# A change to a kernel

A Trainium2 kernel in Tile for eight cores. Each change is traced through the code before it is run; then its result is given, and at the end why.

## The inputs

From the reference program:

~~~python
D_MODEL = 1024
BATCH = 1
SEQ = 128
DEPTH = 2
DEC_BATCH = 1
DEC_SEQ = 512
PAST_LEN = 128
GRID_W = 64
N_MIXERS = 2
N_ATTN_LAYERS = (DEPTH + 1) // 2
N_CHUNK_LAYERS = DEPTH // 2
N_HEADS = 8
Q_RANK = 512
KV_RANK = 256
QK_NOPE = 128
QK_ROPE = 64
QK_DIM = QK_NOPE + QK_ROPE
V_DIM = 128
ATTN_WIDTH = N_HEADS * V_DIM
ATTN_IN = Q_RANK + KV_RANK + QK_ROPE + ATTN_WIDTH
AXIS_ROPE = QK_ROPE // 2
ROPE_THETA = 10000.0
Q_BLOCK = 128
CHUNK = 128
MLP_GROUPS = 8
MLP_WIDTH = 2 * D_MODEL
MLP_IN = 3 * MLP_WIDTH
EPS = 1e-6
kernel_name = 'hybrid_mla_chunkmlp_diffusion_step'
_drawn_inputs = setup_float32
def setup_float32(seed: int = 0) -> dict:
    key = jax.random.key(0)
    ks = jax.random.split(key, 24)
    f32 = jnp.float32
    nrm = lambda k, shape, s: jax.random.normal(k, shape, f32) * s
    gain = lambda k, shape: 1.0 + 0.02 * jax.random.normal(k, shape, f32)
    D = D_MODEL
    return {
        'x_prompt': nrm(ks[0], (BATCH, SEQ, D), 1.0),
        'x_sample': nrm(ks[1], (DEC_BATCH, DEC_SEQ, D), 1.0),
        'cache_ckv': nrm(ks[2], (DEC_BATCH, N_ATTN_LAYERS, PAST_LEN, KV_RANK), 1.0),
        'cache_kpe': nrm(ks[3], (DEC_BATCH, N_ATTN_LAYERS, PAST_LEN, QK_ROPE), 1.0),
        'c': nrm(ks[4], (DEC_BATCH, D), 1.0),
        'c_ctx': nrm(ks[5], (D,), 1.0),
        'norm_g': gain(ks[6], (DEPTH, D)),
        'w_mod': nrm(ks[7], (DEPTH, D, 3 * D), 0.5 * D ** -0.5),
        'b_mod': nrm(ks[8], (DEPTH, 3 * D), 0.02),
        'attn_w_in': nrm(ks[9], (N_ATTN_LAYERS, D, ATTN_IN), D ** -0.5),
        'attn_q_norm_g': gain(ks[10], (N_ATTN_LAYERS, Q_RANK)),
        'attn_kv_norm_g': gain(ks[11], (N_ATTN_LAYERS, KV_RANK)),
        'attn_w_uq': nrm(ks[12], (N_ATTN_LAYERS, Q_RANK, N_HEADS * QK_DIM), Q_RANK ** -0.5),
        'attn_w_ukv': nrm(ks[13], (N_ATTN_LAYERS, KV_RANK, N_HEADS * (QK_NOPE + V_DIM)), KV_RANK ** -0.5),
        'attn_w_o': nrm(ks[14], (N_ATTN_LAYERS, ATTN_WIDTH, D), ATTN_WIDTH ** -0.5),
        'mlp_w_in': nrm(ks[15], (N_CHUNK_LAYERS, D, MLP_IN), D ** -0.5),
        'mlp_v_norm_g': gain(ks[16], (N_CHUNK_LAYERS, MLP_WIDTH)),
        'mlp_v_norm_b': nrm(ks[17], (N_CHUNK_LAYERS, MLP_WIDTH), 0.02),
        'mlp_w_s': nrm(ks[18], (N_CHUNK_LAYERS, MLP_GROUPS, CHUNK, CHUNK), CHUNK ** -0.5),
        'mlp_b_s': 1.0 + nrm(ks[19], (N_CHUNK_LAYERS, MLP_GROUPS, CHUNK), 0.02),
        'mlp_w_o': nrm(ks[20], (N_CHUNK_LAYERS, MLP_WIDTH, D), MLP_WIDTH ** -0.5),
        'final_norm_g': gain(ks[21], (D,)),
    }
def setup_float32(seed=0):
    import zlib
    import numpy as np
    out = dict(_drawn_inputs(seed))
    spreads = {}
    factors = {'cache_ckv': 8.0,
     'cache_kpe': 8.0,
     'norm_g': 2.801,
     'attn_q_norm_g': 8.0,
     'attn_kv_norm_g': 2.824,
     'mlp_v_norm_g': 34.06,
     'mlp_v_norm_b': 31.12,
     'mlp_b_s': 33.128,
     'final_norm_g': 7.346}
    for name, (base, spread) in spreads.items():
        noise = np.random.default_rng([zlib.crc32(name.encode()), seed]).standard_normal(out[name].shape)
        drawn = base * np.exp(spread * noise) if base else spread * noise
        out[name] = __import__('jax').numpy.asarray(drawn.astype(out[name].dtype))
    for name, factor in factors.items():
        out[name] = (out[name] * factor).astype(out[name].dtype)
    return out
def setup_inputs():
    return {k: jnp.asarray(v).astype(jnp.bfloat16) for k, v in setup_float32(0).items()}
~~~

## The kernel

This version passes the check below.

~~~python
import ml_dtypes
import numpy as np
import concourse.bass as bass
from concourse import mybir
G = [list(range(8))]
BF = mybir.dt.bfloat16
F32 = mybir.dt.float32
HF = mybir.dt.float16
ACT = mybir.ActivationFunctionType
ALU = mybir.AluOpType
AX = mybir.AxisListType
EPS = 1e-6
CORES = ("core_a", "core_b", "hbm")
def input_shard_spec():
    return {
        "x_prompt": (None, CORES, None),
        "x_sample": (None, CORES, None),
        "w_mod": (None, None, CORES),
        "b_mod": (None, CORES),
        "attn_w_ukv": (None, None, CORES),
        "mlp_v_norm_g": (None, CORES),
        "mlp_v_norm_b": (None, CORES),
        "mlp_w_s": (None, CORES, None, None),
        "mlp_b_s": (None, CORES, None),
    }
def _rope_table():
    inv = 1.0 / (10000.0 ** (np.arange(0, 32, 2, dtype=np.float32) / 32))
    tab = np.zeros((128, 8, 80), np.float32)
    tab[:64, :, :16] = 1.0
    for d in range(64):
        e, i = d % 32, d % 16
        for r in range(8):
            pos = np.full(64, r, np.float32) if d < 32 else np.arange(64, dtype=np.float32)
            ang = (pos * inv[i]).astype(np.float32)
            tab[d, r, 16:] = np.cos(ang)
            tab[64 + d, r, 16:] = -np.sin(ang) if e < 16 else np.sin(ang)
    return tab
def kernel(tc, ins, outs):
    nc = tc.nc
    with tc.sbuf_pool(name="sb", bufs=1) as sb, tc.sbuf_pool(name="wk", bufs=2) as wk, \
            tc.psum_pool(name="ps", bufs=4) as ps:
        E = mybir.EngineType
        with tc.manual_schedule(engines={E.PE, E.Activation, E.DVE, E.SP}):
            body(tc, nc, ins, outs, sb, wk, ps)
def body(tc, nc, ins, outs, sb, wk, ps):
    def T(shape, dt, name, tag=None):
        return sb.tile(shape, dt, name=name, tag=tag or name)
    def W(shape, dt, name):
        return wk.tile(shape, dt, name=name)
    def W3(shape, dt, name):
        return wk.tile(shape, dt, name=name, bufs=3)
    def P(shape, dt=F32):
        return ps.tile(shape, dt, name="pb", tag="pb")
    def P2(shape, dt=F32):
        return ps2.tile(shape, dt, name="pS", tag="pS")
    def warm(n):
        t = P([128, 512])
        for _ in range(n):
            nc.tensor.matmul(t[:], ones_1[:], wsrc[:])
    def gather(stream, *sends):
        with tc.collective(replica_groups=G, shared_outs=[s[0] for s in sends], sems=len(sends), stream=stream) as cc:
            for r, (dst, src, pattern, mode) in zip(cc.sems, sends):
                n = cc.remote_dma_broadcast_einops(dst, src, remote_sem=r, **{mode: pattern})
                cc.wait_inc(r, n, acquire=[dst])
    mm = nc.tensor.matmul
    V = nc.vector
    A = nc.scalar
    Q = nc.gpsimd
    S = nc.sync
    def after(later, earlier):
        tc.add_manual_dep(later.ins, earlier.ins.name,
                          mybir.DependencyInfo(mybir.DependencyClass.Sync, mybir.DependencyReason.DATA),
                          reason="load order")
        return later
    def rows(w, p=128):
        return w.rearrange("(j p) n -> p j n", p=p)
    tabn = _rope_table()
    bf = ml_dtypes.bfloat16
    cst = np.zeros((128, 256), np.float32)
    cst[:, :128] = np.eye(128)
    cst[:, 128:] = (np.arange(128)[:, None] % 64 == np.arange(128)[None, :] % 64)
    cst_d = nc.inline_tensor(cst.astype(bf), name="cst")
    tab_d = nc.inline_tensor(tabn, name="ropetab")
    eps = T([128, 1], F32, "eps")
    V.memset(eps[:], EPS)
    wsrc = T([128, 512], BF, "wsrc")
    V.memset(wsrc[:], 1.0)
    ones_1 = T([128, 128], BF, "ones_1")
    V.memset(ones_1[:], 1.0)
    lnsc = T([128, 1], F32, "lnsc")
    V.memset(lnsc[:], float(-0.5 * np.log(192.0)))
    cond = T([16, 128], BF, "cond")
    cs = T([128, 256], BF, "cs")
    x = T([80, 1024], BF, "x")
    vrA = T([22, 128], BF, "vrA")
    vrB = T([18, 128], BF, "vrB")
    S.dma_start(out=cond[0:8, :], in_=ins["c_ctx"].rearrange("(j p) -> j p", p=128))
    A.dma_start(out=cs[:], in_=cst_d[:])
    S.dma_start(out=cond[8:16, :], in_=ins["c"].rearrange("a (j p) -> (a j) p", p=128))
    A.dma_start(out=x[16:80, :], in_=ins["x_sample"][0])
    S.dma_start(out=vrA[16:22, :], in_=ins["b_mod"].rearrange("l (j p) -> (l j) p", p=128))
    A.dma_start(out=x[0:16, :], in_=ins["x_prompt"][0])
    wm0 = T([128, 8, 384], BF, "wm0")
    S.dma_start(out=wm0[:], in_=rows(ins["w_mod"][0]))
    A.dma_start(out=vrA[0:16, :], in_=ins["norm_g"].rearrange("l (j p) -> (l j) p", p=128))
    A.preload_act_table_set("natural_log_exp_and_others")
    win = rows(ins["attn_w_in"][0])
    wc = T([128, 8, 832], BF, "wc", "big13")
    S.dma_start(out=wc[:, :, 512:832], in_=win[:, :, 512:832])
    for r0, n, ap in ((0, 4, ins["attn_q_norm_g"]), (4, 2, ins["attn_kv_norm_g"]), (14, 2, ins["mlp_v_norm_g"]),
                      (16, 2, ins["mlp_v_norm_b"])):
        Q.dma_start(out=vrB[r0:r0 + n, :], in_=ap.rearrange("a (j p) -> (a j) p", p=128))
    Q.dma_start(out=vrB[6:14, :], in_=ins["final_norm_g"].rearrange("(j p) -> j p", p=128))
    pid = S.partition_id()
    ident = cs[:, 0:128]
    sel = cs[:, 128:256]
    identh = T([128, 128], HF, "identh")
    ones_q = T([128, 128], BF, "ones_q")
    V.memset(ones_q[:], 1.0 / 512)
    ones_kv = T([128, 128], BF, "ones_kv")
    V.memset(ones_kv[:], 1.0 / 256)
    ones_d = T([128, 128], BF, "ones_d")
    V.memset(ones_d[:], 1.0 / 1024)
    mhalf = T([128, 8], F32, "mhalf")
    V.memset(mhalf[:], -0.5)
    warm(4)
    pc = P([128, 16], BF)
    nc.tensor.transpose(pc[:], cond[:], ident[0:16, 0:16])
    cth = T([128, 16], F32, "cth")
    A.activation(cth[:], pc[:], ACT.Exp, scale=-1.0)
    V.tensor_scalar(cth[:], cth[:], 1.0, None, ALU.add)
    condT = T([128, 2, 8], HF, "condT")
    V.reciprocal(cth[:], cth[:])
    V.tensor_tensor(condT[:].rearrange("p a b -> p (a b)"), pc[:], cth[:], ALU.mult)
    V.tensor_copy(identh[:], ident)
    warm(8)
    vT = T([128, 40], F32, "vT")
    pvA = P([128, 22], BF)
    nc.tensor.transpose(pvA[:], vrA[:], ident[0:22, 0:22])
    V.tensor_copy(vT[:, 0:22], pvA[:])
    xsq = T([80, 1024], BF, "xsq", "x2k")
    xss = T([80, 1], F32, "xss")
    A.activation(xsq[:], x[:], ACT.Square, accum_out=xss[:])
    xrs = T([80, 1], F32, "xrs")
    A.activation(xrs[:], xss[:], ACT.Ln, scale=1.0 / 1024, bias=eps[0:80, :])
    A.activation(xrs[:], xrs[:], ACT.Exp, scale=-0.5)
    xn = T([80, 1024], HF, "xn")
    V.tensor_scalar(xn[:], x[:], xrs[:], None, ALU.mult)
    def modulation(w, brow, name, stream):
        pm = P([128, 3, 2])
        for b in range(3):
            for j in range(8):
                mm(pm[:, b, :], w[:, j, b * 128:(b + 1) * 128], condT[:, :, j], start=(j == 0), stop=(j == 7))
        ms = T([128, 3, 2], F32, name + "s")
        last = V.tensor_tensor(ms[:], pm[:], vT[:, brow:brow + 3].unsqueeze(2).broadcast_to([128, 3, 2]), ALU.add)
        M = T([128, 8, 6], F32, name)
        gather(stream, (M[:], ms[:].rearrange("p a b -> p (a b)"), "R p f -> S p R f", "repeat"))
        Mv = M[:].rearrange("p r (b c) -> p (r b) c", c=2)
        return Mv[:, 0:8, :], Mv[:, 8:16, :], Mv[:, 16:24, :], last
    sh0, sc0, g0, m0_sent = modulation(wm0, 16, "M0", "m0")
    warm(2)
    pxn = P([128, 8, 80], HF)
    for j in range(8):
        nc.tensor.transpose(pxn[:, j, :], xn[:, j * 128:(j + 1) * 128], identh[0:80, 0:80])
    xnT = T([128, 8, 80], HF, "xnT")
    V.tensor_copy(xnT[:], pxn[:])
    after(S.dma_start(out=wc[:, :, 0:512], in_=win[:, :, 0:512]), m0_sent)
    tab1 = T([128, 80], F32, "tab1")
    S.dma_start(out=tab1[:], in_=tab_d[:, bass.ds(pid, 1), :].rearrange("p r t -> p (r t)"))
    wuq = T([128, 4, 1536], BF, "wuq", "b12")
    for h in range(2):
        S.dma_start(out=wuq[:, :, 768 * h:768 * h + 768], in_=rows(ins["attn_w_uq"][0])[:, :, 768 * h:768 * h + 768])
    wukv = T([128, 2, 256], BF, "wukv")
    S.dma_start(out=wukv[:], in_=rows(ins["attn_w_ukv"][0]))
    cc_t = T([128, 256], BF, "cckv")
    S.dma_start(out=cc_t[:], in_=ins["cache_ckv"][0, 0])
    ck_t = T([128, 64], BF, "ckpe")
    S.dma_start(out=ck_t[:], in_=ins["cache_kpe"][0, 0])
    wm1 = T([128, 8, 384], BF, "wm1")
    S.dma_start(out=wm1[:], in_=rows(ins["w_mod"][1]))
    pvB = P([128, 18], BF)
    nc.tensor.transpose(pvB[:], vrB[:], ident[0:18, 0:18])
    V.tensor_copy(vT[:, 22:40], pvB[:])
    px = P([128, 8, 80], BF)
    for j in range(8):
        nc.tensor.transpose(px[:, j, :], x[:, j * 128:(j + 1) * 128], ident[0:80, 0:80])
    xT = T([128, 8, 80], F32, "xT")
    V.tensor_copy(xT[:], px[:])
    warm(8)
    A0 = T([128, 8, 2], F32, "A0")
    V.scalar_tensor_tensor(A0[:], sc0, 1.0, vT[:, 0:8].unsqueeze(2).broadcast_to([128, 8, 2]), ALU.add, ALU.mult)
    hT = T([128, 8, 80], HF, "hT")
    def span(c):
        return (0, 16) if c == 0 else (16, 80)
    shp = [128, 8, 16]
    V.tensor_tensor(hT[:, :, 0:16], xnT[:, :, 0:16], A0[:, :, 0:1].broadcast_to(shp), ALU.mult)
    V.tensor_tensor(hT[:, :, 0:16], hT[:, :, 0:16], sh0[:, :, 0:1].broadcast_to(shp), ALU.add)
    A0h = T([128, 2, 8], HF, "A0h")
    V.tensor_copy(A0h[:, 0, :], A0[:, :, 1])
    V.tensor_copy(A0h[:, 1, :], sh0[:, :, 1])
    for j in (0, 4):
        shp = [128, 4, 64]
        V.tensor_tensor(hT[:, j:j + 4, 16:80], xnT[:, j:j + 4, 16:80], A0h[:, 0, j:j + 4].unsqueeze(2).broadcast_to(shp), ALU.mult)
        V.tensor_tensor(hT[:, j:j + 4, 16:80], hT[:, j:j + 4, 16:80], A0h[:, 1, j:j + 4].unsqueeze(2).broadcast_to(shp), ALU.add)
    def rot(ap, s):
        return ap.rearrange("p j (h s i) -> p j h s i", h=2, s=2)[:, :, :, s, :]
    wk2 = T([128, 8, 128], BF, "wk2")
    Q.tensor_copy(wk2[:, :, 0:64], wc[:, :, 768:832])
    for s in range(2):
        Q.tensor_copy(rot(wk2[:, :, 64:128], s), rot(wc[:, :, 768:832], 1 - s))
    qg, kg, fg, vg_, vb_ = 22, 26, 28, 36, 38
    pq = P([128, 4, 80])
    for b in range(4):
        for j in range(8):
            mm(pq[:, b, :], wc[:, j, b * 128:(b + 1) * 128], hT[:, j, :], start=(j == 0), stop=(j == 7))
    pk = P([128, 3, 80])
    for b in range(3):
        for j in range(8):
            w = wc[:, j, (4 + b) * 128:(5 + b) * 128] if b < 2 else wk2[:, j, :]
            mm(pk[:, b, :], w, hT[:, j, :], start=(j == 0), stop=(j == 7))
    cqr = T([128, 4, 80], HF, "cqr")
    V.tensor_tensor(cqr[:], pq[:], vT[:, qg:qg + 4].unsqueeze(2).broadcast_to([128, 4, 80]), ALU.mult)
    csq = T([128, 6, 80], BF, "csq")
    A.activation(csq[:, 0:4, :], pq[:], ACT.Square)
    A.activation(csq[:, 4:6, :], pk[:, 0:2, :], ACT.Square)
    wq2 = T([128, 4, 8, 128], BF, "wq2")
    wuqh = wuq[:].rearrange("p j (h n) -> p j h n", h=8)
    for h in range(2):
        hh = slice(4 * h, 4 * h + 4)
        Q.tensor_copy(wq2[:, :, hh, 0:64], wuqh[:, :, hh, 128:192])
    for hd in range(8):
        for s in range(2):
            (V if hd < 6 else Q).tensor_copy(rot(wq2[:, :, hd, 64:128], s), rot(wuqh[:, :, hd, 128:192], 1 - s))
    crq = T([128, 2, 80], F32, "crq")
    crk = T([128, 80], F32, "crk")
    sQ = T([128, 8, 2, 80], HF, "sQ")
    pst0 = P([128, 80])
    for b in range(4):
        mm(pst0[:], ones_q[:], csq[:, b, :], start=(b == 0), stop=(b == 3))
    A.activation(crq[:, 0, :], pst0[:], ACT.Ln, bias=eps[:])
    A.activation(crq[:, 0, :], crq[:, 0, :], ACT.Exp, scale=-0.5, bias=lnsc[:])
    V.tensor_tensor(crq[:, 1, :], crq[:, 0, :], tab1[:], ALU.mult)
    def qup(h, b):
        pu = P([128, 4, 80])
        for i in range(4):
            for j in range(4):
                w = wuqh[:, j, 4 * h + i, 0:128] if b == 0 else wq2[:, j, 4 * h + i, :]
                mm(pu[:, i, :], w, cqr[:, j, :], start=(j == 0), stop=(j == 3))
        return pu
    def qev(h, b, pu):
        return V.tensor_tensor(sQ[:, 4 * h:4 * h + 4, b, :], pu[:], crq[:, b:b + 1, :].broadcast_to([128, 4, 80]), ALU.mult)
    pu00 = qup(0, 0)
    pst = P([128, 80])
    for b in range(2):
        mm(pst[:], ones_kv[:], csq[:, 4 + b, :], start=(b == 0), stop=(b == 1))
    A.activation(crk[:], pst[:], ACT.Ln, bias=eps[:])
    A.activation(crk[:], crk[:], ACT.Exp, scale=-0.5)
    csp = T([128, 3, 16], HF, "csp")
    css = T([128, 3, 64], HF, "css")
    V.tensor_tensor(css[:, 2, :], pk[:, 2, 16:80], tab1[:, 16:80], ALU.mult)
    for b in range(2):
        ck_sent = V.scalar_tensor_tensor(css[:, b, :], pk[:, b, 16:80], vT[:, kg + b:kg + b + 1], crk[:, 16:80], ALU.mult, ALU.mult)
    Ck = T([128, 3, 8, 64], HF, "Ck")
    gather("ck", (Ck[:], css[:], "R p b t -> S p b R t", "repeat"))
    qev(0, 0, pu00)
    V.tensor_tensor(csp[:, 2, :], pk[:, 2, 0:16], tab1[:, 0:16], ALU.mult)
    for b in range(2):
        V.scalar_tensor_tensor(csp[:, b, :], pk[:, b, 0:16], vT[:, kg + b:kg + b + 1], crk[:, 0:16], ALU.mult, ALU.mult)
    pu01 = qup(0, 1)
    qev(0, 1, pu01)
    pu10 = qup(1, 0)
    qev(1, 0, pu10)
    pu11 = qup(1, 1)
    q_sent = qev(1, 1, pu11)
    Qs = T([128, 2, 8, 64], HF, "Qs")
    gather("q", (Qs[:], sQ[:, :, :, 16:80], "R p S b t -> S p b R t", "rearrange"))
    Cp = T([128, 8, 48], HF, "Cp")
    gather("cp", (Cp[:], csp[:].rearrange("p a b -> p (a b)"), "R p f -> S p R f", "repeat"))
    Qp = T([128, 8, 2, 16], HF, "Qp")
    gather("qp", (Qp[:], sQ[:, :, :, 0:16], "R p S b t -> S p R b t", "rearrange"))
    wz = T([128, 8, 1024], BF, "wz", "big16")
    after(S.dma_start(out=wz[:, :, 0:512], in_=win[:, :, 832:1344]), q_sent)
    wo = T([128, 8, 1024], BF, "wo")
    wod = rows(ins["attn_w_o"][0])
    S.dma_start(out=wz[:, :, 512:1024], in_=win[:, :, 1344:1856])
    S.dma_start(out=wo[:, :, 0:512], in_=wod[:, :, 0:512])
    pcc = P([128, 3, 128], BF)
    nc.tensor.transpose(pcc[:, 0, :], cc_t[:, 0:128], ident)
    nc.tensor.transpose(pcc[:, 1, :], cc_t[:, 128:256], ident)
    nc.tensor.transpose(pcc[0:64, 2, :], ck_t[:], ident)
    cpT = T([128, 3, 128], BF, "cpT")
    A.copy(cpT[:, 0:2, :], pcc[:, 0:2, :])
    A.copy(cpT[0:64, 2, :], pcc[0:64, 2, :])
    knT = T([128, 512], HF, "knT")
    krT = T([128, 512], HF, "krT")
    vS = T([128, 4, 128], HF, "vS")
    pkp = P([128, 3, 128])
    for j in range(2):
        mm(pkp[:, 0, :], wukv[:, j, 0:128], cpT[:, j, :], start=(j == 0), stop=(j == 1))
    for j in range(2):
        mm(pkp[:, 1, :], cpT[:, j, :], wukv[:, j, 128:256], start=(j == 0), stop=(j == 1))
    mm(pkp[:, 2, :], sel[0:64, :], cpT[0:64, 2, :])
    cKV = T([128, 3, 128], HF, "cKV")
    A.copy(cKV[:], pkp[:])
    pKV = T([128, 3, 128], HF, "pKV")
    sz = T([128, 8, 80], HF, "sz")
    one = T([128, 1], F32, "one")
    V.memset(one[:], 1.0)
    def zmm():
        pz = P2([128, 8, 128])
        for b in range(8):
            for j in range(8):
                mm(pz[:, b, 0:80], wz[:, j, b * 128:(b + 1) * 128], hT[:, j, :], start=(j == 0), stop=(j == 7))
        return pz
    zth = T([128, 8, 80], F32, "zth", "f2560")
    def zexp(pz):
        A.activation(zth[:], pz[:, :, 0:80], ACT.Exp, scale=-1.0)
    def zfinish(pz):
        A.activation(zth[:], zth[:], ACT.Ln, bias=one[:])
        A.activation(zth[:], zth[:], ACT.Exp, scale=-1.0)
        V.tensor_tensor(sz[:], pz[:, :, 0:80], zth[:], ALU.mult)
    def ck(b):
        return Ck[:, b, :, :].rearrange("p r t -> p (r t)")
    pkr = P([128, 512])
    mm(pkr[:], sel, ck(2))
    A.copy(krT[:, 0:512], pkr[:])
    pkn = P([128, 512])
    for j in range(2):
        mm(pkn[:], wukv[:, j, 0:128], ck(j), start=(j == 0), stop=(j == 1))
    V.tensor_copy(knT[:, 0:512], pkn[:])
    Cpv = Cp[:].rearrange("p r (b t) -> p r b t", t=16)
    Cc = T([128, 3, 128], HF, "Cc")
    for b in range(3):
        Q.tensor_copy(Cc[:, b, :].rearrange("p (r t) -> p r t", t=16), Cpv[:, :, b, :])
    Qc = T([128, 2, 128], HF, "Qc")
    for b in range(2):
        Q.tensor_copy(Qc[:, b, :].rearrange("p (r t) -> p r t", t=16), Qp[:, :, b, :])
    pvs = P([128, 4, 128])
    for kt in range(4):
        for j in range(2):
            mm(pvs[:, kt, :], ck(j)[:, kt * 128:(kt + 1) * 128], wukv[:, j, 128:256], start=(j == 0), stop=(j == 1))
    A.copy(vS[:, 0:4, :], pvs[:])
    def qrow(b, q0):
        if q0 == 512:
            return Qc[:, b, :]
        return Qs[:, b, :, :].rearrange("p r t -> p (r t)")[:, q0:q0 + 128]
    attn_psum = tc.psum_pool(name="ps2", bufs=2)
    ps2 = attn_psum.__enter__()
    osend = T([128, 8, 80], HF, "osend")
    own = (512, knT[:], krT[:])
    old = (128, cKV[:, 0, :], cKV[:, 2, :])
    prm = (128, pKV[:, 0, :], pKV[:, 2, :])
    VS5 = [vS[:, k, :] for k in range(4)] + [cKV[:, 1, :]]
    jobs = [(0, [own, old], VS5), (128, [own, old], VS5), (512, [prm], [pKV[:, 1, :]]),
            (256, [own, old], VS5), (384, [own, old], VS5)]
    st = [dict() for _ in jobs]
    def scores(i):
        q0, keys, vts = jobs[i]
        n = 128 * len(vts)
        Sp = P2([128, 640])
        o = 0
        for w, kn, kr in keys:
            mm(Sp[:, o:o + w], qrow(0, q0), kn, start=True, stop=False)
            mm(Sp[:, o:o + w], qrow(1, q0), kr, start=False, stop=True)
            o += w
        st[i].update(n=n, S=Sp)
    def rowmax(i):
        n, Sp = st[i]["n"], st[i]["S"]
        nm = W3([128, 1], F32, "nm")
        V.tensor_reduce(nm[:], Sp[:, 0:n], AX.X, ALU.max, negate=True)
        st[i]["nm"] = nm
    def expo(i):
        n, Sp, nm = (st[i][k] for k in ("n", "S", "nm"))
        pe = W3([128, 640], HF, "pexp")
        sm = W3([128, 1], F32, "sm")
        A.activation(pe[:, 0:n], Sp[:, 0:n], ACT.Exp, bias=nm[:], accum_out=sm[:])
        st[i].update(pe=pe, sm=sm)
    def weights(i):
        n, pe, sm = (st[i][k] for k in ("n", "pe", "sm"))
        rc = W([128, 1], F32, "rc")
        V.reciprocal(rc[:], sm[:])
        pn = W([128, 640], HF, "pnorm")
        V.tensor_scalar(pn[:, 0:n], pe[:, 0:n], rc[:], None, ALU.mult)
        st[i]["pn"] = pn
    def turn(i):
        n, pn = st[i]["n"], st[i]["pn"]
        pt = P([128, 640], HF)
        for k in range(n // 128):
            nc.tensor.transpose(pt[:, k * 128:(k + 1) * 128], pn[:, k * 128:(k + 1) * 128], identh[:])
        st[i]["pt"] = pt
    def turned(i):
        n, pt = st[i]["n"], st[i]["pt"]
        pts = W([128, 640], HF, "pts")
        A.copy(pts[:, 0:n], pt[:, 0:n])
        st[i]["pts"] = pts
    def values(i):
        q0, keys, vts = jobs[i]
        pts = st[i]["pts"]
        po = P([128, 128])
        for k, vt in enumerate(vts):
            mm(po[:], vt, pts[:, k * 128:(k + 1) * 128], start=(k == 0), stop=(k == len(vts) - 1))
        st[i]["po"] = po
    def out(i):
        q0, po = jobs[i][0], st[i]["po"]
        if q0 == 512:
            return V.tensor_copy(osend[:, :, 0:16], po[:].rearrange("p (r t) -> p r t", t=16))
        qt = q0 // 128
        return V.tensor_copy(osend[:, 2 * qt:2 * qt + 2, 16:80], po[:].rearrange("p (r t) -> p r t", t=64))
    def prompt_heads():
        pkr2 = P([128, 3, 128])
        for j in range(2):
            mm(pkr2[:, 0, :], wukv[:, j, 0:128], Cc[:, j, :], start=(j == 0), stop=(j == 1))
        for j in range(2):
            mm(pkr2[:, 1, :], Cc[:, j, :], wukv[:, j, 128:256], start=(j == 0), stop=(j == 1))
        mm(pkr2[:, 2, :], sel, Cc[:, 2, :])
        A.copy(pKV[:], pkr2[:])
    for i in (0, 1):
        scores(i)
        rowmax(i)
        expo(i)
    prompt_heads()
    sh1, sc1, g1, m1_sent = modulation(wm1, 19, "M1", "m1")
    weights(0)
    scores(2)
    rowmax(2)
    expo(2)
    turn(0)
    turned(0)
    weights(1)
    scores(3)
    rowmax(3)
    turn(1)
    expo(3)
    turned(1)
    weights(2)
    values(0)
    out(0)
    scores(4)
    rowmax(4)
    turn(2)
    expo(4)
    turned(2)
    weights(3)
    values(1)
    out(1)
    pz = zmm()
    turn(3)
    turned(3)
    weights(4)
    values(2)
    out(2)
    turn(4)
    zexp(pz)
    turned(4)
    values(3)
    out(3)
    values(4)
    o_sent = out(4)
    zfinish(pz)
    attn_psum.__exit__(None, None, None)
    late_psum = tc.psum_pool(name="ps3", bufs=1)
    ps3 = late_psum.__enter__()
    Or = T([128, 8, 80], HF, "Or")
    gather("o", (Or[:], osend[:], "R p S f -> S p R f", "rearrange"))
    after(S.dma_start(out=wo[:, :, 512:1024], in_=wod[:, :, 512:1024]), o_sent)
    wi = T([128, 8, 768], BF, "wi", "b12")
    wmi = rows(ins["mlp_w_in"][0])
    for k, base in enumerate((2048, 0)):
        S.dma_start(out=wi[:, :, k * 256:(k + 1) * 256], in_=wmi[:, :, bass.ds(pid * 256 + base, 256)])
    ws = T([128, 128], BF, "ws")
    S.dma_start(out=ws[:], in_=ins["mlp_w_s"][0, 0])
    bs = T([1, 128], BF, "bs")
    S.dma_start(out=bs[:], in_=ins["mlp_b_s"][0])
    warm(4)
    A1 = T([128, 8, 2], F32, "A1")
    V.scalar_tensor_tensor(A1[:], sc1, 1.0, vT[:, 8:16].unsqueeze(2).broadcast_to([128, 8, 2]), ALU.add, ALU.mult)
    pck = P([128, 3, 128], HF)
    for b in range(3):
        nc.tensor.transpose(pck[:, b, :], Cc[:, b, :], identh[:])
    cko = T([128, 320], BF, "cko")
    A.copy(cko[:], pck[:].rearrange("p a b -> p (a b)")[:, 0:320])
    def residual(rhs, nk, w, gate, xin, xout, each):
        for blk in range(8):
            pm = P([128, 80])
            for k in range(nk):
                mm(pm[:], w[:, k, blk * 128:(blk + 1) * 128], rhs(k), start=(k == 0), stop=(k == nk - 1))
            for c in (1, 0):
                s, e = span(c)
                V.scalar_tensor_tensor(xout[:, blk, s:e], pm[:, s:e], gate[:, blk, c:c + 1], xin[:, blk, s:e], ALU.mult, ALU.add)
            each(blk)
    go = T([128, 8, 80], HF, "go")
    V.tensor_tensor(go[:], Or[:], sz[:], ALU.mult)
    x1 = T([128, 8, 80], F32, "x1")
    x1q = T([128, 8, 80], BF, "x1q")
    xa = T([128, 8, 80], F32, "xa", "f2560")
    pst1 = ps3.tile([128, 80], F32, name="st", tag="st")
    def each1(blk):
        A.activation(x1q[:, blk, :], x1[:, blk, :], ACT.Square)
        A.activation(xa[:, blk, 16:80], x1[:, blk, 16:80], ACT.Copy, scale=A1[:, blk, 1:2])
        Q.tensor_scalar(xa[:, blk, 0:16], x1[:, blk, 0:16], A1[:, blk, 0:1], None, ALU.mult)
        for k in ((blk - 2,) if blk < 7 else (5, 6, 7)):
            if k >= 0:
                mm(pst1[:], ones_d[:], x1q[:, k, :], start=(k == 0), stop=(k == 7))
    residual(lambda k: go[:, k, :], 8, wo, g0, xT, x1, each1)
    rs1 = T([128, 80], F32, "rs1")
    A.activation(rs1[:], pst1[:], ACT.Ln, bias=eps[:])
    A.activation(rs1[:], rs1[:], ACT.Exp, scale=-0.5)
    A.preload_act_table_set("gelu_apprx_tanh_and_others")
    hsp = T([128, 8, 16], BF, "hsp")
    hss = T([128, 8, 64], BF, "hss")
    Hp = T([128, 8, 128], BF, "Hp")
    H0 = T([128, 4, 8, 64], BF, "H0", "big13")
    H1 = T([128, 4, 8, 64], BF, "H1", "big16")
    H = (H0, H1)
    for hf in range(2):
        j0, j1 = 4 * hf, 4 * hf + 4
        shp = [128, 4, 64]
        V.tensor_tensor(xa[:, j0:j1, 16:80], xa[:, j0:j1, 16:80], rs1[:, 16:80].unsqueeze(1).broadcast_to(shp), ALU.mult)
        V.tensor_tensor(hss[:, j0:j1, :], xa[:, j0:j1, 16:80], sh1[:, j0:j1, 1:2].broadcast_to(shp), ALU.add)
        gather("h%d" % hf, (H[hf][:], hss[:, j0:j1, :], "R p b t -> S p b R t", "repeat"))
    V.tensor_tensor(xa[:, :, 0:16], xa[:, :, 0:16], rs1[:, 0:16].unsqueeze(1).broadcast_to([128, 8, 16]), ALU.mult)
    V.tensor_tensor(hsp[:], xa[:, :, 0:16], sh1[:, :, 0:1].broadcast_to([128, 8, 16]), ALU.add)
    gather("hp", (Hp[:], hsp[:].rearrange("p a b -> p (a b)"), "R p f -> S p R f", "repeat"))
    Hpv = Hp[:].rearrange("p r (b t) -> p r b t", t=16)
    Hc = T([128, 8, 128], BF, "Hc")
    for j in range(8):
        Q.tensor_copy(Hc[:, j, :].rearrange("p (r t) -> p r t", t=16), Hpv[:, :, j, :])
    wo2 = T([128, 16, 1024], BF, "wo2")
    wo2d = rows(ins["mlp_w_o"][0])
    after(S.dma_start(out=wo2[:, 0:2, :], in_=wo2d[:, 0:2, :]), h_sent(V, hss, T, F32))
    S.dma_start(out=wi[:, :, 512:768], in_=wmi[:, :, bass.ds(pid * 256 + 4096, 256)])
    for k in range(1, 2):
        S.dma_start(out=wo2[:, 2 * k:2 * k + 2, :], in_=wo2d[:, 2 * k:2 * k + 2, :])
    warm(10)
    pws = P([128, 128], BF)
    nc.tensor.transpose(pws[:], ws[:], ident)
    wsT = T([128, 128], BF, "wsT")
    V.tensor_copy(wsT[:], pws[:])
    V.tensor_scalar(vT[:, vg_:vg_ + 4], vT[:, vg_:vg_ + 4], 0.5, None, ALU.mult)
    pw1 = P([128, 256])
    mm(pw1[:, 0:128], ones_1[:], wsT[:])
    mm(pw1[:, 128:256], ones_1[0:1, :], bs[:])
    bsb = T([128, 128], F32, "bsb")
    V.tensor_scalar(bsb[:], pw1[:, 128:256], 0.5, None, ALU.mult)
    cdp = T([128, 2, 128], F32, "cdp")
    for k in range(2):
        V.scalar_tensor_tensor(cdp[:, k, :], pw1[:, 0:128], vT[:, vb_ + k:vb_ + k + 1], bsb[:], ALU.mult, ALU.add)
    def hsm(j):
        return H[j // 4][:, j % 4, :, :].rearrange("p r t -> p (r t)")
    def chunk(ci, j):
        return Hc[:, j, :] if ci == 4 else hsm(j)[:, ci * 128:(ci + 1) * 128]
    def PC(shape):
        return late2.tile(shape, F32, name="pc", tag="pc")
    late2_psum = tc.psum_pool(name="ps4", bufs=2)
    late2 = late2_psum.__enter__()
    vg = T([128, 5, 256], F32, "vg")
    vst = T([128, 5, 6], F32, "vst")
    vmv = T([128, 5, 2], F32, "vmv")
    pvv = [P([128, 256]) for _ in range(4)]
    for js in (range(4), range(4, 8)):
        for ci in range(4):
            for j in js:
                mm(pvv[ci][:], chunk(ci, j), wi[:, j, 0:256], start=(j == 0), stop=(j == 7))
    pvv.append(PC([128, 256]))
    for j in range(8):
        mm(pvv[4][:], chunk(4, j), wi[:, j, 0:256], start=(j == 0), stop=(j == 7))
    for ci in range(5):
        A.activation(vg[:, ci, :], pvv[ci][:], ACT.Gelu_apprx_tanh)
        V.bn_stats(vst[:, ci, :], vg[:, ci, :])
        v_sent = V.bn_aggr(vmv[:, ci, :], vst[:, ci, :])
    VS = T([128, 8, 10], F32, "VS")
    gather("v", (VS[:], vmv[:].rearrange("p a b -> p (a b)"), "R p f -> S p R f", "repeat"))
    after(S.dma_start(out=wo2[:, 4:6, :], in_=wo2d[:, 4:6, :]), v_sent)
    for k in range(3, 8):
        S.dma_start(out=wo2[:, 2 * k:2 * k + 2, :], in_=wo2d[:, 2 * k:2 * k + 2, :])
    S.dma_start(out=outs[2][0, 0], in_=cko[:, 0:256])
    S.dma_start(out=outs[3][0, 0], in_=cko[:, 256:320])
    VSv = VS[:].rearrange("p r (c s) -> p c s r", s=2)
    smv = T([128, 5, 2], F32, "smv")
    V.tensor_reduce(smv[:], VSv, AX.X, ALU.add)
    V.tensor_scalar(smv[:], smv[:], 0.125, None, ALU.mult)
    dm = T([128, 5, 8], F32, "dm")
    V.tensor_tensor(dm[:], VSv[:, :, 0, :], smv[:, :, 0:1].broadcast_to([128, 5, 8]), ALU.subtract)
    V.tensor_tensor(dm[:], dm[:], dm[:], ALU.mult)
    dv = T([128, 5], F32, "dv")
    V.tensor_reduce(dv[:], dm[:], AX.X, ALU.add)
    vrs = T([128, 5], F32, "vrs")
    V.tensor_scalar(dv[:], dv[:], 0.125, EPS, ALU.mult, ALU.add)
    V.tensor_tensor(vrs[:], dv[:], smv[:, :, 1], ALU.add)
    Q.tensor_tensor(vrs[:], vrs[:], mhalf[:, 0:5], ALU.pow)
    vn = T([128, 5, 256], BF, "vn")
    for ci in range(5):
        V.tensor_scalar(vn[:, ci, :], vg[:, ci, :], smv[:, ci, 0:1], vrs[:, ci:ci + 1], ALU.subtract, ALU.mult)
    parts = ((0, 512), (512, 128))
    def branch(k, blk, part):
        o, n = parts[part]
        pu = P([128, n])
        c = 256 * k + blk * 128
        for j in range(8):
            mm(pu[:], wi[:, j, c:c + 128], hsm(j) if part == 0 else Hc[:, j, :], start=(j == 0), stop=(j == 7))
        return pu, o, n
    us = T([128, 2, 640], BF, "us")
    for blk in range(2):
        for part in range(2):
            pu, o, n = branch(1, blk, part)
            A.activation(us[:, blk, o:o + n], pu[:], ACT.Gelu_apprx_tanh)
    def spatial(blk):
        for part in range(2):
            o, n = parts[part]
            c0, nch = o // 128, n // 128
            psg = PC([128, nch, 128])
            for i in range(nch):
                mm(psg[:, i, :], vn[:, c0 + i, blk * 128:(blk + 1) * 128], wsT[:])
            s2 = W([128, 4, 128], BF, "s2")
            V.scalar_tensor_tensor(s2[:, 0:nch, :], psg[:], vT[:, vg_ + blk:vg_ + blk + 1],
                                   cdp[:, blk:blk + 1, :].broadcast_to([128, nch, 128]), ALU.mult, ALU.add)
            V.tensor_tensor(us[:, blk, o:o + n], s2[:, 0:nch, :].rearrange("p a b -> p (a b)"), us[:, blk, o:o + n], ALU.mult)
    gs = T([128, 2, 8, 80], BF, "gs")
    def zmul(blk, part):
        return branch(2, blk, part)
    def zfin(blk, part, pzon):
        pz, o, n = pzon
        tz = W([128, 512], BF, "tz")
        A.activation(tz[:, 0:n], pz[:], ACT.Tanh, scale=0.5)
        zz = W([128, 512], BF, "zz")
        V.scalar_tensor_tensor(zz[:, 0:n], tz[:, 0:n], 1.0, pz[:], ALU.add, ALU.mult)
        t = 64 if part == 0 else 16
        dst = gs[:, blk, :, 16:80] if part == 0 else gs[:, blk, :, 0:16]
        V.tensor_tensor(dst, zz[:, 0:n].rearrange("p (r t) -> p r t", t=t),
                        us[:, blk, o:o + n].rearrange("p (r t) -> p r t", t=t), ALU.mult)
    z00 = zmul(0, 0)
    spatial(0)
    zfin(0, 0, z00)
    z01 = zmul(0, 1)
    spatial(1)
    zfin(0, 1, z01)
    zfin(1, 0, zmul(1, 0))
    zfin(1, 1, zmul(1, 1))
    A.preload_act_table_set("natural_log_exp_and_others")
    Gr = T([128, 8, 2, 80], BF, "Gr")
    gather("g", (Gr[:], gs[:], "R p b S t -> S p R b t", "rearrange"))
    x2 = T([128, 8, 80], F32, "x2", "xT")
    x2q = T([128, 8, 80], BF, "x2q", "x1q")
    x2g = T([128, 8, 80], BF, "x2g")
    pst2 = ps3.tile([80, 1], F32, name="st", tag="st")
    py = ps3.tile([80, 8, 128], BF, name="py", tag="py")
    warm(8)
    def fin(blk, first, last):
        nc.tensor.transpose(py[:, blk, :], x2g[:, blk, :], ident)
        mm(pst2[:], x2q[:, blk, :], ones_d[:, 0:1], start=first, stop=last)
    def each2(blk):
        A.activation(x2q[:, blk, :], x2[:, blk, :], ACT.Square)
        A.activation(x2g[:, blk, :], x2[:, blk, :], ACT.Copy, scale=vT[:, fg + blk:fg + blk + 1])
        for k in ((blk - 2,) if blk < 7 else (5, 6, 7)):
            if k >= 0:
                fin(k, k == 0, k == 7)
    residual(lambda k: Gr[:, k // 2, k % 2, :], 16, wo2, g1, x1, x2, each2)
    rs2 = T([80, 1], F32, "rs2")
    A.activation(rs2[:], pst2[:], ACT.Ln, bias=eps[0:80, :])
    A.activation(rs2[:], rs2[:], ACT.Exp, scale=-0.5)
    ys = T([80, 2, 512], BF, "ys", "x2k")
    pyv = py[:].rearrange("p a b -> p (a b)")
    V.tensor_scalar(ys[:, 0, :], pyv[:, 0:512], rs2[:], None, ALU.mult)
    A.activation(ys[:, 1, :], pyv[:, 512:1024], ACT.Copy, scale=rs2[:])
    Y = T([80, 2, 8, 512], BF, "Y", "big16")
    for h in range(2):
        gather("y%d" % h, (Y[:, h], ys[:, h, :], "R p f -> S p R f", "repeat"))
    for h in range(2):
        f = slice(512 * h, 512 * h + 512)
        A.dma_start(out=outs[1][0].rearrange("(r i) n -> i r n", i=64)[:, :, f], in_=Y[16:80, h])
        S.dma_start(out=outs[0][0].rearrange("(r i) n -> i r n", i=16)[:, :, f], in_=Y[0:16, h])
    late2_psum.__exit__(None, None, None)
    late_psum.__exit__(None, None, None)
def h_sent(V, hss, T, F32):
    t = T([128, 1], F32, "h_sent")
    return V.tensor_copy(t[:], hss[:, 7, 63:64])
~~~

## The check

Each version is built for the chip and then run in the instruction-level simulator with its race detector on. The run must end, and the outputs must be finite and agree with the reference within bounds. A version can fail by a data race, a semaphore race, a deadlock, NaN or inf, wrong values, a read of memory that it has not written, or a refusal by the build. The simulator fills memory that was never written with NaN and refuses most reads of bytes that still belong to an earlier tile. Tile gives a tile its slot at its first write; tiles of one tag take their slots in the order in which the code first writes them, while other ready work may be reordered; a deadlock over slots is found when the kernel is built.

## Change 1, to the kernel above

~~~diff
--- before.py
+++ after.py
@@ -2,6 +2,7 @@
 import numpy as np
 import concourse.bass as bass
 from concourse import mybir
+from concourse.libnrt import PhysicalAddress, get_dma_mask_from_physical, logical_to_physical_core_id
 G = [list(range(8))]
 BF = mybir.dt.bfloat16
 F32 = mybir.dt.float32
@@ -662,15 +663,29 @@
     pyv = py[:].rearrange("p a b -> p (a b)")
     V.tensor_scalar(ys[:, 0, :], pyv[:, 0:512], rs2[:], None, ALU.mult)
     A.activation(ys[:, 1, :], pyv[:, 512:1024], ACT.Copy, scale=rs2[:])
-    Y = T([80, 2, 8, 512], BF, "Y", "big16")
+    Y = T([80, 8, 1024], BF, "Y", "big16")
+    to_root(tc, Y, ys[:].rearrange("p a b -> p (a b)"))
     for h in range(2):
-        gather("y%d" % h, (Y[:, h], ys[:, h, :], "R p f -> S p R f", "repeat"))
-    for h in range(2):
-        f = slice(512 * h, 512 * h + 512)
-        A.dma_start(out=outs[1][0].rearrange("(r i) n -> i r n", i=64)[:, :, f], in_=Y[16:80, h])
-        S.dma_start(out=outs[0][0].rearrange("(r i) n -> i r n", i=16)[:, :, f], in_=Y[0:16, h])
+        r = slice(4 * h, 4 * h + 4)
+        eng = (A, S)[h]
+        eng.dma_start(out=outs[1][0].rearrange("(r i) n -> i r n", i=64)[:, r, :], in_=Y[16:80, r, :])
+        eng.dma_start(out=outs[0][0].rearrange("(r i) n -> i r n", i=16)[:, r, :], in_=Y[0:16, r, :])
     late2_psum.__exit__(None, None, None)
     late_psum.__exit__(None, None, None)
+def to_root(tc, dst, src):
+    def phys(arm, rank):
+        return logical_to_physical_core_id(arm.logical - arm.logical % 8 + rank, arm.node_id_4, trn_type="TRN2")
+    with tc.collective(replica_groups=G, shared_outs=[dst[:]], sems=1, stream="y") as cc:
+        (arrived,) = cc.sems
+        for arm in tc.SwitchCoreId([mybir.EngineType.Pool], n=256):
+            rank = arm.logical % 8
+            root = phys(arm, 0)
+            pa = PhysicalAddress.from_phys(root)
+            cc.remote_dma(dst[:, rank, :], src, remote_sem=arrived, pid=pa.pnc, routing_id=pa.rid,
+                          dma_engine_mask=get_dma_mask_from_physical(int(arm) % 128, root))
+            if rank == 0:
+                total = sum(bin(get_dma_mask_from_physical(phys(arm, r), root)).count("1") for r in range(8))
+                cc.wait_inc(arrived, total, acquire=[dst[:]])
 def h_sent(V, hss, T, F32):
     t = T([128, 1], F32, "h_sent")
     return V.tensor_copy(t[:], hss[:, 7, 63:64])
~~~

### Trace

1. The hunks in order.
   - Hunk 1 imports `PhysicalAddress`, `get_dma_mask_from_physical` and `logical_to_physical_core_id`.
   - Hunk 2 reshapes `Y` from `[80, 2, 8, 512]` to `[80, 8, 1024]`, under the same tag `big16` and the same dtype.
   - Hunk 2 removes the two gathers `y0` and `y1`, with their semaphores and waits, and calls `to_root` on the flattened `ys`.
   - Hunk 2 splits the output DMAs by rank halves (`r = slice(4*h, 4*h+4)`) instead of column halves, and each queue (A, S) writes both outputs.
   - Hunk 2 adds `to_root`: one collective on stream `"y"`, one semaphore `arrived`, a switch over core ids on Pool, one `remote_dma` per arm, and a `wait_inc` under `if rank == 0`.

2. Imports. The names are used only in `to_root`. Their bodies are not printed, so their values cannot be formed here. Nothing on the page contradicts the way they are called.

3. Space. The old `Y` is 2·8·512·2 = 16384 bytes per partition. The new one is 8·1024·2 = 16384 bytes. `wz` with tag `big16` is also 8·1024·2 = 16384, so the slot does not grow. `ys` stays at 2048 bytes in `x2k`.

4. Does the new index map put the right columns in the right rows? `ys[:, 0, :]` holds columns 0–511 and `ys[:, 1, :]` holds 512–1023, so `"p a b -> p (a b)"` is a contiguous 1024-column row.
   - The send for rank r goes to `dst[:, rank, :]`, which is [80, 1024], the shape of `src`.
   - For h = 0, r = 0..3: output row 64·r + i of `outs[1]` comes from `Y[16 + i, r, :]`. For h = 1, r = 4..7.
   - For `outs[0]` the row is 16·r + i, from `Y[i, r, :]`.
   - Partitions 0–15 are prompt and 16–79 are sample, as `x` was loaded. The four DMAs cover every row and column once, so on a core where all eight slots have arrived the values are right.

5. Are the source bytes complete before the send? `ys` is written by `V.tensor_scalar` (first half) and `A.activation` (second half), both before `to_root` in the code. Both writers are tracked on tile `ys`, and `src` is a view of that tile, so the Pool sends depend on both.

6. Semaphore count on the root. Each arm sends with the mask `get_dma_mask_from_physical(int(arm) % 128, root)`. The root sums the bit counts of `get_dma_mask_from_physical(phys(arm, r), root)` for r = 0..7.
   - The two agree if `int(arm) % 128` is the physical id that `phys` gives for the same core. The mapping is not printed.
   - The sum includes r = 0, and the rank 0 arm does send to itself, so eight senders meet eight terms.
   - The Trainium skill, on DMA, says only a full completion count means that all data landed. The root waits for the total of all senders, so no intermediate value releases it. No mismatch can be read from these lines.

7. Could a remote write reach the root while `H1` is still in use in that slot? `H1` is read by `hsm(j)` for j ≥ 4 in `branch`, which ends before `gs` is sent. The collective names `shared_outs=[dst[:]]`, the same way the gathers announce their destinations. Further, `ys` on any sender needs `Gr`, which needs `gs` from every rank, the root included; the root's `gs` comes after its last `branch` matmul. So the old readers on the root are done before any peer can have `ys`.

8. What do ranks 1 to 7 receive? Trip rank 0: destination `root = phys(arm, 0)`, slot `dst[:, 0, :]` of the root. Trip rank 3: same `root`, slot `dst[:, 3, :]` of the root. Trip rank 7: same `root`, slot `dst[:, 7, :]` of the root. `pid=pa.pnc` and `routing_id=pa.rid` come from `root` in every arm.
   - The removed gather had the pattern `"R p f -> S p R f"` with mode `repeat`, which gave every receiver S all R blocks. The new form gives all R blocks to one receiver.
   - On ranks 1 to 7, therefore, no instruction on any core writes a byte of the local `Y`.

9. Do ranks 1 to 7 still read `Y`? The output DMAs stand after `to_root` in `body`, outside any arm and outside any `if rank == 0`:
   `eng.dma_start(out=outs[1][0]...[:, r, :], in_=Y[16:80, r, :])` and `eng.dma_start(out=outs[0][0]..., in_=Y[0:16, r, :])`.
   Every core runs them. Rank 3, h = 0 reads `Y[16:80, 0:4, :]`, which is 4·2048 = 8192 bytes on each of 64 partitions.

10. What lies in those bytes on rank 3? The slot `big16` was written first by `wz` (16384 bytes per partition), then by `H1` (4·8·64·2 = 4096 bytes per partition). Nothing else under that tag writes it before `Y`. So the DMA on rank 3 reads bytes that belonged to `H1` and `wz`, under the name `Y`. The check refuses a read of bytes that still belong to an earlier tile, and it counts a read of memory that was not written as a failure.

11. Might something close that? `shared_outs=[dst[:]]` makes `Y` an output of the collective for dependency tracking, so the build sees a writer and need not object. That is a declaration and moves no bytes. `wait_inc(..., acquire=[dst[:]])` exists only in the rank 0 arm, so the other seven cores do not even acquire the tile. Whether the check compares only the root's output is not printed, but the read happens during the run, before any comparison, on seven of eight cores.

12. Is there a hang? Ranks 1 to 7 have no wait on `arrived`, and nothing increments their copy of it. The root's wait is fed by all eight sends, none of which depends on the root's wait. No cycle shows. The output DMAs on the other ranks need only the Pool arm to be issued.

13. Operand legality. The remote DMA runs SBUF to SBUF, BF to BF, 80 partitions, with no PSUM operand. The output DMAs keep the source partition in dim 0 and end in a contiguous run of 1024. The Trainium skill requires remote writes and crossbar transposes to be kept apart; no DMA here transposes, since all transposes are on TensorE.

14. Weighing. On rank 0 the chain of `remote_dma`, `arrived` and `wait_inc` gives a complete and correctly placed `Y`. On ranks 1 to 7 the unguarded output DMAs read a `Y` that no core wrote, over bytes of `wz` and `H1`, on every schedule. The refused read comes before any stale value could be compared. The doubt left is whether the declared `shared_outs` counts as ownership on the other ranks while only the root's output is compared, in which case the version would pass. The forecast is a read of another tile's data.

Verdict before the run: it reads memory that it has not written, or goes out of bounds (chance of passing: 27 in 100).

### Result

The version read memory that it had not written, or went out of bounds.

~~~text
concourse.bass_interp.WorkerFailure: Worker process crashed during simulation: 2 (exit code 1), 3 (exit code 1), 4 (exit code 1), 5 (exit code 1), 6 (exit code 1), 7 (exit code 1), 8 (exit code 1)
Worker 2 raised RuntimeError: Attempt to read data for sbuf tensor Y_1442 (id: 152) accessed memory that's potentially conflicting with
- wz_483 (line 48, id: 55)
(The other workers' errors are in this exception's `raised`, and on stderr.)
~~~

## Trying a fix

Steps 8 to 10 found it: workers 2 to 8, likely ranks 1 to 7, read `Y_1442`, which nothing fills there, over `wz_483` in `big16`. The repair must confine the four output DMAs to rank 0, where `arrived` covers `Y`; a Pool core switch does so.

~~~diff
--- before.py
+++ after.py
@@ -666,9 +666,10 @@
     Y = T([80, 8, 1024], BF, "Y", "big16")
     to_root(tc, Y, ys[:].rearrange("p a b -> p (a b)"))
-    for h in range(2):
-        r = slice(4 * h, 4 * h + 4)
-        eng = (A, S)[h]
-        eng.dma_start(out=outs[1][0].rearrange("(r i) n -> i r n", i=64)[:, r, :], in_=Y[16:80, r, :])
-        eng.dma_start(out=outs[0][0].rearrange("(r i) n -> i r n", i=16)[:, r, :], in_=Y[0:16, r, :])
+    for arm in tc.SwitchCoreId([mybir.EngineType.Pool], n=256):
+        if arm.logical % 8 == 0:
+            for h in range(2):
+                r = slice(4 * h, 4 * h + 4)
+                Q.dma_start(out=outs[1][0].rearrange("(r i) n -> i r n", i=64)[:, r, :], in_=Y[16:80, r, :])
+                Q.dma_start(out=outs[0][0].rearrange("(r i) n -> i r n", i=16)[:, r, :], in_=Y[0:16, r, :])
     late2_psum.__exit__(None, None, None)
     late_psum.__exit__(None, None, None)
~~~

Ranks 1 to 7 no longer read `Y`, and on rank 0 the reads after the first join wait for the announced total on `arrived`. The tile sizes stay as they were. Two doubts remain: the check may compare `outs[0]` and `outs[1]` on every core, seven of which no longer write them, and the build may not take plain DMAs in a core switch. The name `to_root` makes the first less likely. Chance of passing: 62 in 100.

The patched version passed the check.

The pass bears out that the reads of a `Y` that nothing filled were the fault; the patched version was not run on a chip. The printed error shows such a read on worker 2 alone. Workers 3 to 8 crashed too, and the code gives them the same reads, but their errors are not printed. The guard removes those reads and cures the fault. "must confine" is too strong: pushing every block to every core would also end them, but would undo the change. Ranks 1 to 7 no longer write `outs[0]` and `outs[1]`, and the root gives up the split over the `A` and `S` queues.

## Why change 1 failed

On each core a plain DMA may read from an SBUF tile only bytes that a local instruction or an arriving push has written into that tile in that core's memory, and a `remote_dma` into SBUF writes its destination core alone. All pushes go to the single `root` in `to_root`, and the check refuses a DMA's read of bytes that still belong to an earlier tile, here `wz`. Before the change the `repeat` gathers filled `Y` on every receiver. A wait could not have helped: nothing was pushed to the seven other cores.

On a chip the failing version's root would receive a complete `Y`. The others would copy leftover `wz` and `H1` bytes to outputs that the patched version leaves unwritten there, so only the checker objects.

The trace in hindsight. Steps 8 to 10 decided it.

Step 11 is false in "the other seven cores do not even acquire the tile": a dependent after the join waits for the largest count over the arms, and the join pads the others. Step 12 is false in "Ranks 1 to 7 have no wait on `arrived`" for the same reason. It is also false in "nothing increments their copy of it", since the join pads that count, and in "need only the Pool arm to be issued", since the output DMAs follow the join and wait for the padded count. Its finding of no hang agrees with the patched version, which keeps `to_root` unchanged and ran to its end.

Steps 2 and 6 rested on mapping helpers that are not printed. Step 14's doubt, that the `shared_outs` declaration might count as ownership on the other ranks, is settled: it does not. Which core's outputs the check compares is still not printed, but the pass shows that it does not need ranks 1 to 7 to write `outs[0]` and `outs[1]`.

To carry over. When a broadcast to all cores becomes a send to one root, list every later read of the destination that still runs on the other cores, and find the instruction that writes those bytes there; a declared shared output or an announced count writes nothing.
